# A change to a kernel

A Trainium2 kernel in Tile. Each change is traced through the code before it is run; then its result is given, and at the end why.

## The inputs

From the reference program:

~~~python
D_MODEL = 1024
BATCH = 1
SEQ = 512
DEPTH = 1
DEC_BATCH = 1
DEC_SEQ = 512
PAST_LEN = 128
N_MEM = 256
EPS = 1e-6
S5_WIDTH = D_MODEL // 2
S5_GROUP = 16
S5_GROUPS = S5_WIDTH // S5_GROUP
S5_STATE = 64
DIFF_HEADS = 4
DIFF_DH = D_MODEL // 16
DIFF_VDH = 2 * DIFF_DH
DIFF_QK_WIDTH = 2 * DIFF_HEADS * DIFF_DH
DIFF_WIDTH = DIFF_HEADS * DIFF_VDH
X_HEADS = 4
X_DH = D_MODEL // 8
X_WIDTH = X_HEADS * X_DH
BRANCH_WIDTH = D_MODEL // 2
N_BRANCH = 3
D_FF = -(-8 * D_MODEL // (3 * 256)) * 256
ROPE_THETA = 500000.0
ROPE_DIM = DIFF_DH // 4
Q_BLOCK = 128
IN_SPLITS = (S5_WIDTH,
             S5_WIDTH + DIFF_QK_WIDTH,
             S5_WIDTH + 2 * DIFF_QK_WIDTH,
             S5_WIDTH + 2 * DIFF_QK_WIDTH + DIFF_WIDTH,
             S5_WIDTH + 2 * DIFF_QK_WIDTH + DIFF_WIDTH + X_WIDTH)
IN_COLS = IN_SPLITS[-1] + N_BRANCH * D_MODEL
kernel_name = 'hybrid_s5_diffattn_memory_encoder'
~~~

## The kernel

This version passes the check below. Parts that the changes do not touch are left out, as marked.

~~~python
import math
from contextlib import ExitStack
import numpy as np
import concourse.bass as bass
import concourse.tile as tile
from concourse import mybir
from concourse._compat import with_exitstack
F32 = mybir.dt.float32
F32R = mybir.dt.float32r
I32 = mybir.dt.int32
AF = mybir.ActivationFunctionType
ALU = mybir.AluOpType
AX = mybir.AxisListType
PSUM = bass.MemoryType.PSUM
DRAM = bass.MemoryType.DRAM
P = 128
L = 512
DM = 1024
KD = DM // P
NS = 2
NT = NS * L
# ... lines 22 to 25 left out
T = 8
NC = L // T
G = 32
# ... lines 29 to 38 left out
def encoder(ctx: ExitStack, tc: tile.TileContext, a, out):
    nc = tc.nc
    V, S, PO, PE = nc.vector, nc.scalar, nc.gpsimd, nc.tensor
    cst = ctx.enter_context(tc.tile_pool(name="cst", bufs=1))
    wp = ctx.enter_context(tc.tile_pool(name="wp", bufs=2))
    rp = ctx.enter_context(tc.tile_pool(name="rp", bufs=2))
    pools = {}
    def open_tags(es, side=None, **tags):
        for tag, n in tags.items():
            pools[tag] = es.enter_context(tc.tile_pool(name=tag, bufs=n, side=side, reuse_waits="tile"))
    def open_banks(**tags):
        bank_es.close()
        for tag, n in tags.items():
            pools[tag] = bank_es.enter_context(tc.tile_pool(name=tag, bufs=n, space=PSUM, reuse_waits="tile"))
    bank_es = ExitStack()
    open_tags(ctx, ld=3)
    xp_es, phase = ExitStack(), ExitStack()
    open_tags(xp_es, side="right", xp=2 * KD)
    drp = ctx.enter_context(tc.tile_pool(name="drp", bufs=1, space=DRAM))
    def slot(tag, shape=(P, NT), dt=F32, name="sl"):
        return pools[tag].tile(list(shape), dt, tag=tag, name=name)
    def bank(tag="mm"):
        return pools[tag].tile([P, 512], F32, tag=tag, name="bk" + tag)
    def aux():
        return bank("tr")
    ident = cst.tile([P, P], F32, name="ident")
# ... lines 65 to 70 left out
    S.activation(out=ones, in_=ident, func=AF.Copy, scale=0.0, bias=1.0)
    epsc = cst.tile([P, 1], F32, name="epsc")
    V.memset(epsc, EPS)
    def vcol(name, i=0):
        o = VEC[name][0] + i
        return vec[:, o : o + 1]
    def split(hi, lo, src, scale=None):
        if scale is None:
            S.copy(hi, src)
            V.tensor_tensor(out=lo, in0=src, in1=hi.bitcast(F32), op=ALU.subtract)
        else:
            S.activation(out=hi, in_=src, func=AF.Copy, scale=scale)
            V.scalar_tensor_tensor(out=lo, in0=src, scalar=scale, in1=hi.bitcast(F32), op0=ALU.mult, op1=ALU.subtract)
    def weight(src, n=DM, tag=None):
        wf = wp.tile([P, DM], F32, tag="wf", name="wf")
        nc.sync.dma_start(wf[:, :n], src)
        wh, wl = (slot(tag, dt=F32R, name=n_) if tag else wp.tile([P, DM], F32R, tag=n_, name=n_) for n_ in ("wh", "wl"))
        split(wh[:, :n], wl[:, :n], wf[:, :n])
        return wh, wl
    def mm3(outs, wh, wl, xs, k, nk):
        ws = slice(k * P, (k + 1) * P)
        for s, (xh, xl) in enumerate(xs):
            PE.matmul(outs[s], wh[:, ws], xh, start=(k == 0), stop=False)
            PE.matmul(outs[s], wh[:, ws], xl, start=False, stop=False)
        for s, (xh, xl) in enumerate(xs):
            PE.matmul(outs[s], wl[:, ws], xh, start=False, stop=(k == nk - 1))
    def proj(src, hi, lo, nk=KD, seqs=(0, 1)):
        wh, wl = weight(src, nk * P)
        outs = [bank() for _ in seqs]
        for k in range(nk):
            mm3(outs, wh, wl, [(hi[k][:, s * L : (s + 1) * L], lo[k][:, s * L : (s + 1) * L]) for s in seqs], k, nk)
        return outs
    def sum_sq(acc, x_, first, n=L, eng=PO):
        if first:
            S.square(acc[:, :n], x_)
        else:
            sq = rp.tile([P, L], F32, tag="nsq", name="nsq", bufs=2)
            S.square(sq[:, :n], x_)
            eng.tensor_tensor(out=acc[:, :n], in0=acc[:, :n], in1=sq[:, :n], op=ALU.add)
    def new_acc():
        return rp.tile([P, L], F32, tag="acc", name="acc", bufs=2)
    def rstd(acc, n, nt=4):
        ss = aux()
        for t in range(nt):
            PE.matmul(ss[:, t : t + 1], acc[:, t * P : (t + 1) * P], onec[:, 0:1], start=(t == 0), stop=(t == nt - 1))
        rs = rp.tile([P, 4], F32, tag="rs", name="rs", bufs=4)
        S.activation(out=rs[:, :nt], in_=ss[:, :nt], func=AF.Sqrt, scale=1.0 / n, bias=epsc)
        V.reciprocal(rs[:, :nt], rs[:, :nt])
        rh, rl = (rp.tile([P, 4], F32R, tag=n_, name=n_) for n_ in ("rh", "rl"))
        split(rh[:, :nt], rl[:, :nt], rs[:, :nt])
        bc = aux()
        for i, (r_, eng) in enumerate(((rh, V), (rl, PO))):
            dg = rp.tile([P, 4, P], F32R, tag="dg", name="dg")
            eng.tensor_tensor(out=dg[:, :nt], in0=ident.unsqueeze(1).broadcast_to([P, nt, P]),
                              in1=r_[:, :nt].bitcast(F32).unsqueeze(2).broadcast_to([P, nt, P]), op=ALU.mult)
            PE.matmul(bc[:, : nt * P], ones, dg[:, :nt].rearrange("p t n -> p (t n)"), start=(i == 0), stop=(i == 1))
        return rs, bc
    open_banks(mm=4, tr=4)
    bD = drp.tile([3, 4, P, NT], F32, name="bD")
    gD = drp.tile([24, P, NT], F32, name="gD")
# ... lines 131 to 179 stand in the diff
        for _ in range(n):
            t = next(todo)
            o = proj(a["w_in"][20 + t], xh, xl)
# ... lines 183 to 194 stand in the diff
    open_tags(phase, zt=2, zy=4, zs=8)
    zh = [slot("zs", dt=F32R, name=f"zh{t}") for t in range(4)]
    zl = [slot("zs", dt=F32R, name=f"zl{t}") for t in range(4)]
    zs = []
    for t in range(4):
        ut, yt = slot("zt", [P, T, NS, NC], name="zu"), slot("zy", [P, T, NS, NC], name="zy")
        nc.sync.dma_start(ut, uD[t * P : (t + 1) * P])
        nc.sync.dma_start(yt, yD[t * P : (t + 1) * P])
        V.scalar_tensor_tensor(out=yt, in0=ut, scalar=vcol("s5_d", t), in1=yt, op0=ALU.mult, op1=ALU.add)
        S.square(ut, yt)
        V.tensor_scalar(out=ut, in0=ut, scalar1=0.044715, scalar2=1.0, op0=ALU.mult, op1=ALU.add)
        V.tensor_tensor(out=ut, in0=ut, in1=yt, op=ALU.mult)
        S.activation(out=ut, in_=ut, func=AF.Tanh, scale=math.sqrt(2.0 / math.pi))
        V.scalar_tensor_tensor(out=yt, in0=ut, scalar=1.0, in1=yt, op0=ALU.add, op1=ALU.mult)
        for s in range(NS):
            split(*(z_[t][:, s * L : (s + 1) * L].rearrange("p (j c) -> p j c", j=T) for z_ in (zh, zl)), yt[:, :, s, :], scale=0.5)
        zs.append(yt)
# ... lines 212 to 214 left out
    for t in range(4):
        o = proj(a["w_glu"][t], zh, zl, 4)
        sg = slot("zt", name="sg")
        for s in range(NS):
            S.activation(out=sg[:, s * L : (s + 1) * L], in_=o[s], func=AF.Tanh, scale=0.5, bias=bh[:, t : t + 1])
        for s in range(NS):
            g_ = sg[:, s * L : (s + 1) * L].rearrange("p (j c) -> p j c", j=T)
            V.scalar_tensor_tensor(out=g_, in0=g_, scalar=1.0, in1=zs[t][:, :, s, :], op0=ALU.add, op1=ALU.mult)
        nc.sync.dma_start(bD[0, t], sg)
    phase.close()
    def softmax_parts(pool, sc, n, scale, nm):
        nb = pool.tile([P, 1], F32, tag=nm + "nb", name="nb")
        V.tensor_reduce(out=nb, in_=sc, axis=AX.X, op=ALU.max, negate=True)
        if scale != 1.0:
            V.tensor_scalar_mul(nb, nb, scale)
        e = pool.tile([P, n], F32, tag=nm + "e", name="e")
        sm = pool.tile([P, 1], F32, tag=nm + "s", name="sm")
        S.activation(out=e, in_=sc, func=AF.Exp, bias=nb, scale=scale, accum_out=sm)
# ... lines 233 to 236 left out
    open_tags(ves, v=4)
    open_tags(phase, mkv=8)
    open_tags(mes, mt=4, mem=8)
    lp = mes.enter_context(tc.tile_pool(name="lam", bufs=1, reuse_waits="tile"))
    lv = lp.tile([P, 4, 64], F32, tag="lv", name="lv", bufs=1)
    nc.sync.dma_start(lv, a["lamv"])
    V.tensor_tensor(out=lv[:, 0:2, :], in0=lv[:, 0:2, :], in1=lv[:, 2:4, :], op=ALU.mult)
    ld = lp.tile([P, 2], F32, tag="ld", name="ld", bufs=1)
    V.tensor_reduce(out=ld, in_=lv[:, 0:2, :], axis=AX.X, op=ALU.add)
    le = exp_small(nc, lp, ld, 2)
    nlam = cst.tile([P, 1], F32, name="nlam")
    V.tensor_scalar(out=nlam, in0=le[:, 1:2], scalar1=1.0, scalar2=-LAMBDA_INIT, op0=ALU.mult, op1=ALU.add)
    V.tensor_tensor(out=nlam, in0=nlam, in1=le[:, 0:1], op=ALU.subtract)
# ... lines 250 to 253 left out
    acc = new_acc()
# ... lines 255 to 263 left out
    for h in range(4):
        wh, wl = weight(a["w_mk"][h])
# ... lines 266 to 268 left out
        if h == 0:
            mbc = slot("mt", [P, L], name="mbc")
            mrs, bc = rstd(acc, DM)
            S.copy(mbc, bc)
# ... lines 273 to 276 left out
        V.tensor_tensor(out=mf, in0=o, in1=mbc, op=ALU.mult)
        split(th, tl, mf)
        mkh.append(th)
        mkl.append(tl)
    ob = [bank() for _ in range(4)]
    for c in range(4):
        wh, wl = weight(a["w_mv"][c])
        for kk in range(2):
            kt = 2 * c + kk
            wsl = slice(kk * L, kk * L + L)
            for i in range(4):
                tk = slice(i * P, (i + 1) * P)
                PE.matmul(ob[i], mhk[kt][:, tk], wh[:, wsl], start=(kt == 0), stop=False)
                PE.matmul(ob[i], mhk[kt][:, tk], wl[:, wsl], start=False, stop=False)
                PE.matmul(ob[i], mlk[kt][:, tk], wh[:, wsl], start=False, stop=(kt == KD - 1))
    mvh, mvl = [], []
    for s in range(NS):
        vh = slot("mkv", [P, 2, L], F32R, "mvh")
        vl = slot("mkv", [P, 2, L], F32R, "mvl")
        for j in range(2):
            split(vh[:, j, :], vl[:, j, :], ob[2 * s + j], scale=mrs[:, 2 * s + j : 2 * s + j + 1])
        mvh.append(vh)
        mvl.append(vl)
    gates(NG[3])
    mes.close()
    open_banks(mm=2, sc=3, tr=2, oo=1)
    open_tags(phase, xT=4)
    xa = phase.enter_context(tc.tile_pool(name="xa", bufs=2, reuse_waits="tile"))
    res_ = ExitStack()
# ... lines 306 to 316 stand in the diff
        for s in range(NS):
            ob = [bank(), bank()]
            for kt in range(KD):
                wh, wl = ws[kt // 4]
                wsl = slice(kt % 4 * 256, kt % 4 * 256 + 256)
                for i in range(4):
                    dst = ob[i // 2][:, (i % 2) * 256 : (i % 2) * 256 + 256]
                    tk = slice(s * L + i * P, s * L + (i + 1) * P)
                    PE.matmul(dst, xh[kt][:, tk], wh[:, wsl], start=(kt == 0 and i % 2 == 0), stop=False)
                    PE.matmul(dst, xh[kt][:, tk], wl[:, wsl], start=False, stop=False)
# ... lines 327 to 333 stand in the diff
        o = proj(a["w_in"][16 + h], xh, xl)
# ... lines 335 to 343 stand in the diff
                vv = v_half(0)
            ms = slice(s * NMEM, (s + 1) * NMEM)
            pTh = slot("xT", [P, 2, L], F32R, "xpTh")
            pTl = slot("xT", [P, 2, L], F32R, "xpTl")
            for lt in range(4):
                qh, ql = (q_[:, lt * P : (lt + 1) * P] for q_ in qs[s])
                sc = bank("sc")
                PE.matmul(sc[:, :NMEM], qh, mkh[h][:, ms], start=True, stop=False)
                PE.matmul(sc[:, :NMEM], qh, mkl[h][:, ms], start=False, stop=False)
                PE.matmul(sc[:, :NMEM], ql, mkh[h][:, ms], start=False, stop=True)
                e, r = softmax_parts(xa, sc[:, :NMEM], NMEM, P ** -0.5, "x")
                V.tensor_scalar_mul(e, e, r)
                tr = aux()
                for j in range(2):
                    PE.transpose(tr[:, j * P : (j + 1) * P], e[:, j * P : (j + 1) * P], ident)
                split(pTh[:, :, lt * P : (lt + 1) * P], pTl[:, :, lt * P : (lt + 1) * P],
                      tr[:, : 2 * P].rearrange("p (j q) -> p j q", j=2))
            oo = bank("oo")
            hs = slice(h * P, (h + 1) * P)
            for j in range(2):
                PE.matmul(oo, mvh[s][:, j, hs], pTh[:, j, :], start=(j == 0), stop=False)
                PE.matmul(oo, mvh[s][:, j, hs], pTl[:, j, :], start=False, stop=False)
                PE.matmul(oo, mvl[s][:, j, hs], pTh[:, j, :], start=False, stop=(j == 1))
            osb = xa.tile([P, L], F32, tag="osb", name="xosb", bufs=1)
            S.copy(osb, oo)
            nc.sync.dma_start(bD[2, h, :, s * L : (s + 1) * L], osb)
            gates(NG_X[h][s])
    phase.close()
    open_tags(phase, v2=2, qk=7, pT=4)
    ap_ = phase.enter_context(tc.tile_pool(name="att", bufs=2, reuse_waits="tile"))
    mask = [(i + 8) if i < 8 else (i - 8 if i < 16 else i) for i in range(32)]
    LO, HI = slice(0, 64), slice(64, P)
    def qk_tile(mt, is_q):
        o = proj(a["w_in"][mt], xh, xl)
        m0, m1 = (slot("qk", [P, NT], F32R, n_) for n_ in ("m0", "m1"))
        kl = None if is_q else slot("qk", [P, NT], F32R, "kl")
# ... lines 380 to 389 stand in the diff
                    S.activation(out=m_[own, cs], in_=t1[own], func=AF.Copy, scale=0.125)
                    V.scalar_tensor_tensor(out=m_[other, cs], in0=t1[own], scalar=0.125, in1=m_[own, cs].bitcast(F32),
                                           op0=ALU.mult, op1=ALU.subtract)
                else:
                    S.copy(m_[own, cs], t1[own])
                    nc.sync.dma_start(m_[other, cs].bitcast(F32), m_[own, cs].bitcast(F32))
                    V.tensor_tensor(out=kl[own, cs], in0=t1[own], in1=m_[own, cs].bitcast(F32), op=ALU.subtract)
        return (m0, m1) if is_q else (m0, m1, kl)
    def attend(h, s, q, kk, v):
        cs = slice(s * L, (s + 1) * L)
        oo = bank("oo")
        vs = slice((h % 2) * P, (h % 2) * P + P)
        vh, vl = v
        for qh in range(2):
            pH = slot("pT", [P, 4, 2 * P], F32R, "pH")
            pL = slot("pT", [P, 4, 2 * P], F32R, "pL")
            for q2 in range(2):
                q0 = s * L + (2 * qh + q2) * P
                er = []
                for mp in range(2):
                    rows = slice(mp * 64, mp * 64 + 64)
                    sc = bank("sc")
                    PE.matmul(sc, q[mp][:, q0 : q0 + P], kk[mp][:, cs], start=True, stop=False)
                    PE.matmul(sc, q[mp][rows, q0 : q0 + P], kk[2][rows, cs], start=False, stop=True)
                    er.append(softmax_parts(ap_, sc, L, 1.0, f"d{mp}"))
# ... lines 415 to 418 left out
                tr = aux()
                for j in range(4):
                    PE.transpose(tr[:, j * P : (j + 1) * P], e0[:, j * P : (j + 1) * P], ident)
                split(pH[:, :, q2 * P : (q2 + 1) * P], pL[:, :, q2 * P : (q2 + 1) * P], tr.rearrange("p (j q) -> p j q", j=4))
            od = oo[:, qh * 2 * P : (qh + 1) * 2 * P]
            for j in range(4):
                PE.matmul(od, vh[:, j, vs], pH[:, j, :], start=(j == 0), stop=False)
# ... lines 426 to 428 left out
        S.activation(out=osb, in_=oo, func=AF.Copy, scale=g04)
        acc = new_acc()
        sum_sq(acc, oo, True)
        _, bc = rstd(acc, P)
        V.tensor_tensor(out=osb, in0=osb, in1=bc, op=ALU.mult)
# ... lines 434 to 444 left out
    def merge(n, b, ms, first=False, last=False):
        for m in ms:
            gt = slot("ld", name="gl")
# ... lines 448 to 451 left out
            for s in range(NS):
                cs = slice(s * L, (s + 1) * L)
# ... lines 454 to 492 left out
    open_tags(phase, ms=16)
    ves = ExitStack()
    open_tags(ves, z=6)
# ... lines 496 to 499 left out
    open_tags(tes, side="right", th0=2, tl0=2)
    ses = ExitStack()
    open_tags(ses, side="right", x1=4, xr=2, ts=1)
    x1D = drp.tile([KD, P, NT], F32, name="x1D")
    x1 = {}
    accs = [new_acc() for _ in range(NS)]
    def out_tile(m, s, w):
        cs = slice(s * L, (s + 1) * L)
        xr = slot("xr", [P, L], name="xr")
# ... lines 509 to 512 left out
        V.tensor_tensor(out=x1[m][:, cs], in0=ps, in1=xr, op=ALU.add)
        nc.sync.dma_start(x1D[m, :, cs], x1[m][:, cs])
        sum_sq(accs[s], x1[m][:, cs], m == 0)
    def operands(i):
        xa_, xb_ = x1[i], x1[i + 4]
        S.activation(out=xa_, in_=xa_, func=AF.Copy, scale=vcol("norm_ffn", i))
        V.tensor_scalar_mul(xb_, xb_, vcol("norm_ffn", i + 4))
        b11, b12, b21, b22 = xa_[:, 0:L], xa_[:, L:NT], xb_[:, 0:L], xb_[:, L:NT]
        t_ = slot("ts", [P, 4, L], name="ts")
        V.tensor_tensor(out=t_[:, 0], in0=b12, in1=b11, op=ALU.subtract)
        PO.tensor_tensor(out=t_[:, 2], in0=b22, in1=b12, op=ALU.subtract)
        V.tensor_tensor(out=t_[:, 1], in0=b22, in1=t_[:, 0], op=ALU.subtract)
        V.tensor_tensor(out=t_[:, 3], in0=b21, in1=t_[:, 1], op=ALU.subtract)
# ... lines 526 to 533 left out
    def weights4(i):
        a1, a2 = (wp.tile([P, DM], F32, tag="wf", name="wf") for _ in range(2))
        nc.sync.dma_start(a1, a["w_fg"][i])
        nc.sync.dma_start(a2, a["w_fu"][i])
        res = {}
        def sp(pool, src, sfx, *names):
            n = len(names) * H
            wh, wl = (pool.tile([P, DM], F32R, tag=t_ + sfx, name=t_, bufs=2) for t_ in ("wh", "wl"))
# ... lines 542 to 548 left out
        PO.tensor_tensor(out=s12[:, :H], in0=a2[:, :H], in1=a2[:, H:], op=ALU.add)
        PO.tensor_tensor(out=s12[:, H:], in0=s12[:, :H], in1=a1[:, :H], op=ALU.subtract)
        PO.tensor_tensor(out=s34[:, H:], in0=a1[:, H:], in1=s12[:, H:], op=ALU.subtract)
        PO.tensor_tensor(out=s34[:, :H], in0=a1[:, :H], in1=a2[:, :H], op=ALU.subtract)
# ... lines 553 to 565 left out
    x1[3], x1[7] = slot("x1", name="x1_3"), slot("x1", name="x1_7")
# ... lines 567 to 571 left out
    open_tags(phase, th1=2, tl1=2, ws=2)
# ... lines 573 to 578 left out
    ap2 = phase.enter_context(tc.tile_pool(name="ffn", bufs=1, reuse_waits="tile"))
# ... lines 580 to 582 left out
        wh, wl = w
# ... lines 584 to 612 left out
    for i in range(KFF):
# ... lines 614 to 619 left out
        def summed(tag, p_, other, bufs=1):
            t_ = ap2.tile([P, L], F32, tag=tag, name=tag, bufs=bufs)
# ... lines 622 to 625 left out
        if i == 0:
            for s in range(NS):
                _, bc = rstd(accs[s], DM)
# ... lines 629 to 640 left out
        for s, gf, up in ((0, gf0, up0), (1, gf1, up1)):
            cs = slice(s * L, (s + 1) * L)
# ... lines 643 to 650 left out
    open_tags(phase, yo=4)
    aes = ExitStack()
    open_tags(aes, side="right", aa=14, ab=14)
    y, y2 = [], []
    def final(acc, c0, n):
        cs = slice(c0, c0 + n)
        _, bc = rstd(acc, DM, n // P)
# ... lines 658 to 663 left out
    for bi, nb in enumerate(FBLK):
# ... lines 665 to 673 left out
        for parts in (((0, L),), ((L, L // 2),), ((L + L // 2, L // 2),)) if last else (((0, L), (L, L)),):
            acc = new_acc() if last else None
            for m in range(KD):
# ... lines 677 to 680 left out
                elif bi == 1:
                    xr = slot("ld", name="xr1")
# ... lines 683 to 694 left out
                for o_, (c, n) in zip(o, parts):
# ... lines 696 to 699 left out
                    if last:
                        sum_sq(acc, y[m][:, c : c + n], m == 0, n, V if m == KD - 1 else PO)
            if last:
                final(acc, *parts[0])
        f0 += nb
    phase.close()
    aes.close()
    bank_es.close()
# ... lines 708 to 710 left out
for _n, _c in (("norm_mix", 8), ("norm_mem", 8), ("norm_ffn", 8), ("norm_final", 8), ("s5_d", 4), ("s5_b_glu", 4),
# ... lines 712 to 714 left out
def exp_small(nc, pool, x, n):
    V = nc.vector
    def tl(nm):
        return pool.tile([P, n], F32, tag=f"ex{n}{nm}", name="ex" + nm, bufs=1)
    xc, t, k, f, p = (tl(c) for c in "xtkfp")
    V.tensor_scalar(out=xc, in0=x, scalar1=-87.0, scalar2=88.0, op0=ALU.max, op1=ALU.min)
    V.tensor_scalar(out=t, in0=xc, scalar1=1.4426950408889634, scalar2=ROUND + 127.0, op0=ALU.mult, op1=ALU.add)
    V.tensor_scalar(out=k, in0=t, scalar1=-(ROUND + 127.0), scalar2=None, op0=ALU.add)
    V.scalar_tensor_tensor(out=f, in0=k, scalar=-0.693359375, in1=xc, op0=ALU.mult, op1=ALU.add)
    V.scalar_tensor_tensor(out=f, in0=k, scalar=2.12194440e-4, in1=f, op0=ALU.mult, op1=ALU.add)
    cs = [1.0 / math.factorial(i) for i in range(1, 9)]
    V.tensor_scalar_mul(p, f, cs[7])
    for i in range(6, -1, -1):
        V.scalar_tensor_tensor(out=p, in0=p, scalar=cs[i], in1=f, op0=ALU.add, op1=ALU.mult)
    V.tensor_scalar(out=k.bitcast(I32), in0=t.bitcast(I32), scalar1=23, scalar2=None, op0=ALU.logical_shift_left)
    V.scalar_tensor_tensor(out=p, in0=p, scalar=1.0, in1=k, op0=ALU.add, op1=ALU.mult)
    V.tensor_scalar(out=t, in0=x, scalar1=-87.34, scalar2=None, op0=ALU.is_ge)
    V.tensor_tensor(out=p, in0=p, in1=t, op=ALU.mult)
    return p
def s5_gen(k):
# ... lines 735 to 751 stand in the diff
    V.tensor_tensor(out=th, in0=li, in1=step, op=ALU.mult)
    V.tensor_scalar(out=ea, in0=ea, scalar1=-87.0, scalar2=1.0 / 128.0, op0=ALU.max, op1=ALU.mult)
    E = sm("E")
    V.tensor_scalar_mul(E, ea, 1.0 / math.factorial(8))
    for i in range(7, 0, -1):
        V.scalar_tensor_tensor(out=E, in0=E, scalar=1.0 / math.factorial(i), in1=ea, op0=ALU.add, op1=ALU.mult)
    for i in range(7):
        V.scalar_tensor_tensor(out=E, in0=E, scalar=2.0, in1=E, op0=ALU.add, op1=ALU.mult)
    n_, hh = sm("n_"), sm("hh")
    V.tensor_scalar(out=n_, in0=th, scalar1=1.0 / (2.0 * math.pi), scalar2=ROUND, op0=ALU.mult, op1=ALU.add)
    V.tensor_scalar(out=n_, in0=n_, scalar1=-ROUND, scalar2=None, op0=ALU.add)
    c1 = 6.28125
    c2 = float(np.float32(np.round((2 * math.pi - c1) * 2 ** 20) / 2 ** 20))
    c3 = 2 * math.pi - c1 - c2
    V.scalar_tensor_tensor(out=hh, in0=n_, scalar=-c1, in1=th, op0=ALU.mult, op1=ALU.add)
    V.scalar_tensor_tensor(out=hh, in0=n_, scalar=-c2, in1=hh, op0=ALU.mult, op1=ALU.add)
    V.scalar_tensor_tensor(out=hh, in0=n_, scalar=-c3, in1=hh, op0=ALU.mult, op1=ALU.add)
    V.tensor_scalar_mul(hh, hh, 0.5)
    h2, sh, ch = sm("h2"), sm("sh"), sm("ch")
    V.tensor_tensor(out=h2, in0=hh, in1=hh, op=ALU.mult)
# ... lines 772 to 776 left out
        V.scalar_tensor_tensor(out=sh, in0=sh, scalar=sc[i], in1=h2, op0=ALU.add, op1=ALU.mult)
        V.scalar_tensor_tensor(out=ch, in0=ch, scalar=cc[i], in1=h2, op0=ALU.add, op1=ALU.mult)
    V.scalar_tensor_tensor(out=sh, in0=sh, scalar=1.0, in1=hh, op0=ALU.add, op1=ALU.mult)
    V.tensor_scalar(out=ch, in0=ch, scalar1=1.0, scalar2=None, op0=ALU.add)
    sn, cm = sm("sn"), sm("cm")
    V.scalar_tensor_tensor(out=sn, in0=sh, scalar=2.0, in1=ch, op0=ALU.mult, op1=ALU.mult)
    V.scalar_tensor_tensor(out=cm, in0=sh, scalar=-2.0, in1=sh, op0=ALU.mult, op1=ALU.mult)
    pr = pp.tile([P, 9, G], F32, name="pr")
    pi = pp.tile([P, 9, G], F32, name="pi")
    V.memset(pr[:, 0, :], 1.0)
    V.memset(pi[:, 0, :], 0.0)
    cp1 = sm("cp1")
    V.tensor_scalar(out=cp1, in0=cm, scalar1=1.0, scalar2=None, op0=ALU.add)
    V.scalar_tensor_tensor(out=pr[:, 1, :], in0=E, scalar=1.0, in1=cp1, op0=ALU.add, op1=ALU.mult)
    V.scalar_tensor_tensor(out=pi[:, 1, :], in0=E, scalar=1.0, in1=sn, op0=ALU.add, op1=ALU.mult)
    def cmul(eng, outr, outi, ar, ai, br, bi, t1, t2):
        eng.tensor_tensor(out=t1, in0=ar, in1=br, op=ALU.mult)
        eng.tensor_tensor(out=t2, in0=ai, in1=bi, op=ALU.mult)
        eng.tensor_tensor(out=outr, in0=t1, in1=t2, op=ALU.subtract)
        eng.tensor_tensor(out=t1, in0=ar, in1=bi, op=ALU.mult)
        eng.tensor_tensor(out=t2, in0=ai, in1=br, op=ALU.mult)
        eng.tensor_tensor(out=outi, in0=t1, in1=t2, op=ALU.add)
    ta, tb = (pp.tile([P, 512], F32, name=n_) for n_ in ("ta", "tb"))
    t84a = ta[:, : 8 * G].rearrange("p (e g) -> p e g", g=G)
    t84b = tb[:, : 8 * G].rearrange("p (e g) -> p e g", g=G)
    for n in (1, 2, 4):
        bsh = [P, n, G]
        cmul(V, pr[:, n + 1 : 2 * n + 1, :], pi[:, n + 1 : 2 * n + 1, :],
             pr[:, n : n + 1, :].broadcast_to(bsh), pi[:, n : n + 1, :].broadcast_to(bsh),
             pr[:, 1 : n + 1, :], pi[:, 1 : n + 1, :], t84a[:, :n, :], t84b[:, :n, :])
    mr, gr, gi, dn = sm("mr"), sm("gr"), sm("gi"), sm("dn")
    V.tensor_tensor(out=mr, in0=E, in1=cp1, op=ALU.mult)
    V.tensor_tensor(out=mr, in0=mr, in1=cm, op=ALU.add)
    V.tensor_tensor(out=dn, in0=lr, in1=lr, op=ALU.mult)
    V.tensor_tensor(out=gi, in0=li, in1=li, op=ALU.mult)
    V.tensor_tensor(out=dn, in0=dn, in1=gi, op=ALU.add)
    V.reciprocal(dn, dn)
# ... lines 814 to 884 stand in the diff
                    gg = g4 * 4 + g
                    PE.matmul(ps[:, g * P : (g + 1) * P], w_[:, gg * P : (gg + 1) * P], u_[:, 8 * o + gg, :], start=True, stop=True)
                pv = ps.rearrange("p (q c) -> p q c", c=NC)
# ... lines 888 to 893 stand in the diff
    for i in range(2, NC):
        p_ = sp.tile([P, 2, G * NS], F32, tag="p_", name="p_")
        q_ = sp.tile([P, 2, G * NS], F32, tag="q_", name="q_")
        V.tensor_tensor(out=p_, in0=sv[:, :, :, i - 1], in1=l8rv, op=ALU.mult)
# ... lines 898 to 954 stand in the diff
        for j in range(8):
            nc.sync.dma_start(w_[j * 16 : (j + 1) * 16], gv[:, :, (7 - j) * 16 : (7 - j) * 16 + 128])
        x2 = slot("x2", [P, 2, 8 * NS, NC], name="x2")
# ... lines 958 to 964 stand in the diff
                gg = g4 * 4 + g
                d_ = ps[:, g * P : (g + 1) * P]
                PE.matmul(d_, w_[:, gg, :], u_[:, 8 * o + gg, :], start=True, stop=False)
                PE.matmul(d_, c_r[:, gg, :], x2[:, 0, 2 * gg : 2 * gg + 2, :].rearrange("p s c -> p (s c)"), start=False, stop=False)
                PE.matmul(d_, c_n[:, gg, :], x2[:, 1, 2 * gg : 2 * gg + 2, :].rearrange("p s c -> p (s c)"), start=False, stop=True)
            S.copy(y_[:, 4 * g4 : 4 * g4 + 4, :].rearrange("p g c -> p (g c)"), ps)
        for j in range(8):
            nc.sync.dma_start(yv[j, :, gs], y_[j * 16 : (j + 1) * 16])
    yield
    rt.close()
    st.close()
def _tok(x):
    return x.reshape(NC, T, *x.shape[1:]).swapaxes(0, 1).reshape(L, *x.shape[1:])
def _mtiles(w):
    K, M = w.shape
    return np.ascontiguousarray(w.reshape(K // P, P, M // P, P).transpose(2, 1, 0, 3)).reshape(M // P, P, K)
def _moving(w, kc):
    K, N = w.shape
    return np.ascontiguousarray(w.reshape(K // (P * kc), kc, P, N).transpose(0, 2, 1, 3)).reshape(K // (P * kc), P, kc * N)
def _cols(v):
    return v.reshape(-1, P).T
def _rope():
# ... lines 987 to 990 left out
    for b in (0, 64):
        c[b : b + 8], c[b + 8 : b + 16] = cos.T, cos.T
        s[b : b + 8], s[b + 8 : b + 16] = -sin.T, sin.T
    c, s = c.astype(np.float32), s.astype(np.float32)
    return {"rope_c": c, "rope_s": s}
def layout(i):
# ... lines 997 to 999 left out
    a["xT"] = x.reshape(NS, L, KD, P).transpose(0, 3, 2, 1)
    mem = np.concatenate([i["mem_prompt"][0], i["mem_sample"][0]])
    a["memT"] = mem.reshape(2 * NMEM, KD, P).transpose(2, 1, 0)
    w = i["w_in"][0]
    a["w_in"] = _mtiles(w)
# ... lines 1005 to 1014 left out
    vecs = {"norm_mix": i["norm_mix"][0], "norm_mem": i["norm_mem"][0], "norm_ffn": i["norm_ffn"][0],
            "norm_final": i["norm_final"], "s5_d": i["s5_d"][0], "s5_b_glu": i["s5_b_glu"][0],
            "diff_subln": i["diff_subln"][0]}
    a["vecs"] = np.concatenate([_cols(vecs[n]) for n in VEC], axis=1)
    a["ident"] = np.eye(P, dtype=np.float32)
    a.update(_rope())
    lam = np.stack([i["diff_lambda_q1"][0], i["diff_lambda_q2"][0], i["diff_lambda_k1"][0], i["diff_lambda_k2"][0]])
    a["lamv"] = np.broadcast_to(lam[None], (P, 4, 64))
    dpg = lambda v: v.transpose(0, 2, 1).reshape(P, G)
    a["lam_re"] = dpg(i["s5_lambda_re"][0])
    a["lam_im"] = dpg(i["s5_lambda_im"][0])
    a["log_step"] = dpg(np.broadcast_to(i["s5_log_step"][0][:, :, None], (2, G, 64)))
# ... lines 1027 to 1033 stand in the diff
def unlayout(o):
    y = o.transpose(0, 3, 2, 1).reshape(NS, T, NC, DM).swapaxes(1, 2).reshape(NS, 1, L, DM)
    return np.ascontiguousarray(y[0]), np.ascontiguousarray(y[1])
def kernel(**inputs):
    import concourse.bacc as bacc
    from concourse.bass_utils import run_bass_kernel_spmd
    arrays = {"in_" + k_: v_ for k_, v_ in layout(inputs).items()}
    nc = bacc.Bacc("TRN2", target_bir_lowering=False, num_devices=1)
    a = {k_[3:]: nc.dram_tensor(k_, v_.shape, F32, kind="ExternalInput").ap() for k_, v_ in arrays.items()}
    out = nc.dram_tensor("out_y", (NS, P, KD, L), F32, kind="ExternalOutput").ap()
    with tile.TileContext(nc, schedule_with_timeline_sim=True) as tc:
# ... lines 1045 to 1047 left out
~~~

## The check

Each version is built for the chip and then run in the instruction-level simulator with its race detector on. The run must end, and the outputs must be finite and agree with the reference within bounds. A version can fail by a data race, a semaphore race, a deadlock, NaN or inf, wrong values, a read of memory that it has not written, or a refusal by the build. The simulator fills memory that was never written with NaN and refuses most reads of bytes that still belong to an earlier tile. Tile gives a tile its slot at its first write; tiles of one tag take their slots in the order in which the code first writes them, while other ready work may be reordered; a deadlock over slots is found when the kernel is built.

## Change 1, to the kernel above

~~~diff
--- before.py
+++ after.py
@@ -131,49 +131,41 @@
     yD = drp.tile([512, T, NS, NC], F32, name="yD")
     uD = drp.tile([512, T, NS, NC], F32, name="uD")
     kx = Ctx()
-    kx.__dict__.update(tc=tc, nc=nc, a=a, slot=slot, open_tags=open_tags, aux=aux, drp=drp, ident=ident, split=split, proj=proj,
-                      vcol=vcol, uD=uD, yD=yD)
+    kx.__dict__.update(tc=tc, nc=nc, a=a, slot=slot, open_tags=open_tags, aux=aux, drp=drp, ident=ident, vcol=vcol, uD=uD, yD=yD)
     s5 = s5_gen(kx)
-    next(s5)
-    xes = ExitStack()
-    open_tags(xes, side="right", xt=4)
     xh = [slot("xp", dt=F32R, name=f"xh{k}") for k in range(KD)]
     xl = [slot("xp", dt=F32R, name=f"xl{k}") for k in range(KD)]
-    uh = [slot("sl", dt=F32R, name=f"uh{t}") for t in range(4)]
-    ul = slot("su", [P, 4, DM], F32R, "ul")
-    xrs, xbc, accs = [], [], []
+    for s in range(NS):
+        for k in range(KD):
+            nc.sync.dma_start(xl[k].bitcast(F32)[:, s * L : (s + 1) * L], a["xT"][s, :, k, :])
+        if s == 0:
+            next(s5)
+    accs = [new_acc() for _ in range(NS)]
+    uw = [weight(a["w_in"][t]) for t in range(2)]
     for s in range(NS):
         cs = slice(s * L, (s + 1) * L)
-        acc = new_acc()
-        accs.append(acc)
-        for i in range(4):
-            xt = slot("xt", [P, 2, L], name="xt")
-            nc.sync.dma_start(xt, a["xT"][s, :, 2 * i : 2 * i + 2, :])
-            if s == 0:
-                wf = wp.tile([P, DM], F32, tag="wf", name="wf")
-                nc.sync.dma_start(wf, a["w_in"][i])
-            for j in range(2):
-                k = 2 * i + j
-                split(xh[k][:, cs], xl[k][:, cs], xt[:, j, :], scale=vcol("norm_mix", k))
-                sum_sq(acc, xt[:, j, :], k == 0)
-            if s == 0:
-                split(uh[i], ul[:, i], wf)
-    for s in range(NS):
-        cs = slice(s * L, (s + 1) * L)
-        outs = [bank() for _ in range(4)]
         for k in range(KD):
-            for t in range(4):
-                mm3([outs[t]], uh[t], ul[:, t], [(xh[k][:, cs], xl[k][:, cs])], k, KD)
-        b_ = cst.tile([P, L], F32, name=f"xbc{s}")
-        rs, bc = rstd(accs[s], DM)
-        S.copy(b_, bc)
-        xrs.append(rs)
-        xbc.append(b_)
-        for t in range(4):
-            ut = slot("ld", [P, T, NC], name="ut")
-            V.tensor_tensor(out=ut.rearrange("p j c -> p (j c)"), in0=outs[t], in1=b_, op=ALU.mult)
-            nc.sync.dma_start(uD[t * P : (t + 1) * P, :, s, :], ut)
-    xes.close()
+            sum_sq(accs[s], xl[k].bitcast(F32)[:, cs], k == 0, eng=V)
+        _, bc = rstd(accs[s], DM)
+        for k in range(KD):
+            x_ = xl[k].bitcast(F32)[:, cs]
+            V.scalar_tensor_tensor(out=x_, in0=x_, scalar=vcol("norm_mix", k), in1=bc, op0=ALU.mult, op1=ALU.mult)
+            S.copy(xh[k][:, cs], x_)
+            V.tensor_tensor(out=xl[k][:, cs], in0=x_, in1=xh[k].bitcast(F32)[:, cs], op=ALU.subtract)
+    def x_of(k, s):
+        return xh[k][:, s * L : (s + 1) * L], xl[k][:, s * L : (s + 1) * L]
+    for t2 in range(2):
+        if t2:
+            uw = [weight(a["w_in"][2 + t]) for t in range(2)]
+        us = [slot("ld", [P, T, NS, NC], name="ut") for _ in range(2)]
+        for s in range(NS):
+            for t in range(2):
+                o = bank()
+                for k in range(KD):
+                    mm3([o], *uw[t], [x_of(k, s)], k, KD)
+                S.copy(us[t][:, :, s, :], o.rearrange("p (j c) -> p j c", c=NC))
+        for t in range(2):
+            nc.sync.dma_start(uD[(2 * t2 + t) * P : (2 * t2 + t + 1) * P], us[t])
     next(s5)
     todo = iter(range(24))
     def gates(n):
@@ -183,12 +175,10 @@
             gt = slot("ld", name="gt")
             for s in range(NS):
                 cs = slice(s * L, (s + 1) * L)
-                V.tensor_tensor(out=gt[:, cs], in0=o[s], in1=xbc[s], op=ALU.mult)
-                S.activation(out=gt[:, cs], in_=gt[:, cs], func=AF.Tanh, scale=0.5)
+                S.activation(out=gt[:, cs], in_=o[s], func=AF.Tanh, scale=0.5)
             nc.sync.dma_start(gD[t], gt)
     next(s5)
     gates(NG[0])
-    next(s5)
     next(s5)
     gates(NG[1])
     next(s5, None)
@@ -306,11 +296,9 @@
     rpp = res_.enter_context(tc.tile_pool(name="rope", bufs=1, side="right", reuse_waits="tile"))
     rope = []
     for nm in ("c", "s"):
-        rs2 = [rpp.tile([P, L], F32, tag=f"r{nm}{s}", name=f"r{nm}{s}") for s in range(NS)]
-        for s in range(NS):
-            nc.sync.dma_start(rs2[s], a["rope_" + nm])
-            PO.tensor_tensor(out=rs2[s], in0=rs2[s], in1=xbc[s], op=ALU.mult)
-        rope.append(rs2)
+        r_ = rpp.tile([P, L], F32, tag=f"r{nm}", name=f"r{nm}")
+        nc.sync.dma_start(r_, a["rope_" + nm])
+        rope.append(r_)
     def v_half(hf):
         ws = [weight(a["w_v"][hf, c]) for c in range(2)]
         res = []
@@ -327,7 +315,7 @@
                     PE.matmul(dst, xl[kt][:, tk], wh[:, wsl], start=False, stop=(kt == KD - 1 and i % 2 == 1))
             vh, vl = (slot("v2" if hf == 1 and s == 0 else "v", [P, 4, 256], F32R, n_) for n_ in ("vh", "vl"))
             for t in range(4):
-                split(vh[:, t, :], vl[:, t, :], ob[t // 2][:, (t % 2) * 256 : (t % 2) * 256 + 256], scale=xrs[s][:, t : t + 1])
+                split(vh[:, t, :], vl[:, t, :], ob[t // 2][:, (t % 2) * 256 : (t % 2) * 256 + 256])
             res.append((vh, vl))
         return res
     for h in range(4):
@@ -335,9 +323,7 @@
         qs = []
         for s in range(NS):
             qh, ql = (xa.tile([P, L], F32R, tag=n_, name=n_, bufs=3) for n_ in ("qh", "ql"))
-            qf = xa.tile([P, L], F32, tag="qf", name="qf", bufs=1)
-            V.tensor_tensor(out=qf, in0=o[s], in1=xbc[s], op=ALU.mult)
-            split(qh, ql, qf)
+            split(qh, ql, o[s])
             qs.append((qh, ql))
         for s in range(NS):
             if 2 * h + s == VPOS[0]:
@@ -380,10 +366,10 @@
         for s in range(NS):
             cs = slice(s * L, (s + 1) * L)
             t1 = ap_.tile([P, L], F32, tag="t1", name="t1", bufs=1)
-            V.tensor_tensor(out=t1, in0=o[s], in1=rope[0][s], op=ALU.mult)
+            V.tensor_tensor(out=t1, in0=o[s], in1=rope[0], op=ALU.mult)
             t2 = ap_.tile([P, L], F32, tag="t2", name="t2", bufs=1)
             V.stream_shuffle(t2, o[s], mask)
-            PO.tensor_tensor(out=t2, in0=t2, in1=rope[1][s], op=ALU.mult)
+            PO.tensor_tensor(out=t2, in0=t2, in1=rope[1], op=ALU.mult)
             PO.tensor_tensor(out=t1, in0=t1, in1=t2, op=ALU.add)
             for m_, own, other in ((m0, LO, HI), (m1, HI, LO)):
                 if is_q:
@@ -735,17 +721,24 @@
     tc, nc, a, slot, aux, drp, ident = k.tc, k.nc, k.a, k.slot, k.aux, k.drp, k.ident
     V, S, PO, PE = nc.vector, nc.scalar, nc.gpsimd, nc.tensor
     st, pre, rt = ExitStack(), ExitStack(), ExitStack()
-    k.open_tags(st, sl=4, it=1, su=1)
+    k.open_tags(st, su=1)
     sp = st.enter_context(tc.tile_pool(name="s5", bufs=1, reuse_waits="tile"))
     cp = rt.enter_context(tc.tile_pool(name="s5c", bufs=1, side="right", reuse_waits="tile"))
+    k.open_tags(rt, side="right", it=3, wb=4)
     pp = pre.enter_context(tc.tile_pool(name="s5p", bufs=1, reuse_waits="tile"))
+    lr, li, ls = (pp.tile([P, G], F32, tag="m_" + n_, name=n_) for n_ in ("lr", "li", "ls"))
+    nc.sync.dma_start(lr, a["lam_re"])
+    nc.sync.dma_start(li, a["lam_im"])
+    nc.sync.dma_start(ls, a["log_step"])
+    br, bi = pp.tile([P, G, 16], F32, name="br"), pp.tile([P, G, 16], F32, name="bi")
+    cr, cn = cp.tile([P, G, 16], F32, name="cr"), cp.tile([P, G, 16], F32, name="cn")
+    nc.sync.dma_start(br, a["b_re"])
+    nc.sync.dma_start(bi, a["b_im"])
+    nc.sync.dma_start(cr, a["c_re"])
+    nc.sync.dma_start(cn, a["c_im"])
     yield
     def sm(nm, n=G):
         return pp.tile([P, n], F32, tag="m_" + nm, name=nm)
-    lr, li, ls = sm("lr"), sm("li"), sm("ls")
-    nc.sync.dma_start(lr, a["lam_re"])
-    nc.sync.dma_start(li, a["lam_im"])
-    nc.sync.dma_start(ls, a["log_step"])
     step = exp_small(nc, pp, ls, G)
     ea, th = sm("ea"), sm("th")
     V.tensor_tensor(out=ea, in0=lr, in1=step, op=ALU.mult)
@@ -814,71 +807,95 @@
     cmul(V, gi, gr, pi[:, 1, :], mr, lr, li, ta[:, :G], tb[:, :G])
     V.tensor_tensor(out=gr, in0=gr, in1=dn, op=ALU.mult)
     V.tensor_tensor(out=gi, in0=gi, in1=dn, op=ALU.mult)
-    br, bi = pp.tile([P, G, 16], F32, name="br"), pp.tile([P, G, 16], F32, name="bi")
-    cr, cn = cp.tile([P, G, 16], F32, name="cr"), cp.tile([P, G, 16], F32, name="cn")
-    nc.sync.dma_start(br, a["b_re"])
-    nc.sync.dma_start(bi, a["b_im"])
-    nc.sync.dma_start(cr, a["c_re"])
-    nc.sync.dma_start(cn, a["c_im"])
     V.tensor_scalar_mul(cn, cn, -1.0)
     b_r, b_i = cp.tile([P, G, 16], F32, name="b_r"), cp.tile([P, G, 16], F32, name="b_i")
     bs = [P, G, 16]
-    cmul(PO, b_r, b_i, br, bi, gr.unsqueeze(2).broadcast_to(bs), gi.unsqueeze(2).broadcast_to(bs),
+    cmul(V, b_r, b_i, br, bi, gr.unsqueeze(2).broadcast_to(bs), gi.unsqueeze(2).broadcast_to(bs),
          ta.rearrange("p (g h) -> p g h", h=16), tb.rearrange("p (g h) -> p g h", h=16))
-    qr = pp.tile([P, 8, G], F32, name="qr")
-    qi = pp.tile([P, 8, G], F32, name="qi")
-    for (o_, s_) in ((qr, pr), (qi, pi)):
-        V.tensor_copy(o_[0:64], s_[0:64, 7::-1, :])
-        V.tensor_copy(o_[64:128], s_[64:128, 0:8, :])
-    qtr = pp.tile([P, 8, G], F32, name="qtr")
-    qti = pp.tile([P, 8, G], F32, name="qti")
-    b8 = [P, 8, G]
-    cmul(V, qtr, qti, qr, qi, gr.unsqueeze(1).broadcast_to(b8), gi.unsqueeze(1).broadcast_to(b8), t84a, t84b)
-    qD = []
-    for nm, q_ in (("r", qtr), ("i", qti)):
-        d_ = drp.tile([8, G, P], F32, name="qD" + nm)
-        tr = aux()
-        for j in range(2):
-            PE.transpose(tr[:, j * P : (j + 1) * P], q_[:, 4 * j : 4 * j + 4, :].rearrange("p e g -> p (e g)"), ident)
-        qs = pp.tile([P, 2, P], F32, tag="qs", name="qs")
-        V.tensor_copy(qs.rearrange("p j q -> p (j q)"), tr[:, : 2 * P])
-        nc.sync.dma_start(d_.rearrange("(j e) g q -> (e g) j q", j=2), qs)
-        qD.append(d_)
+    qr, qi = cp.tile([P, 8, G], F32, name="qr"), cp.tile([P, 8, G], F32, name="qi")
     xr_, xi_ = cp.tile([P, 8, G], F32, name="xr_"), cp.tile([P, 8, G], F32, name="xi_")
-    for (o_, s_) in ((xr_, pr), (xi_, pi)):
-        V.tensor_copy(o_[0:64], s_[0:64, 1:9, :])
-        V.tensor_copy(o_[64:128], s_[64:128, 8:0:-1, :])
+    for (q_, x_, s_) in ((qr, xr_, pr), (qi, xi_, pi)):
+        S.copy(q_[0:64], s_[0:64, 7::-1, :])
+        S.copy(q_[64:128], s_[64:128, 0:8, :])
+        S.copy(x_[0:64], s_[0:64, 1:9, :])
+        S.copy(x_[64:128], s_[64:128, 8:0:-1, :])
     l8r = sp.tile([P, 2, G, NS], F32, name="l8r")
     l8i = sp.tile([P, 2, G, NS], F32, name="l8i")
     for s in range(NS):
         for ri in range(2):
-            V.tensor_copy(l8r[:, ri, :, s], pr[:, 8, :])
-        V.tensor_scalar_mul(l8i[:, 0, :, s], pi[:, 8, :], -1.0)
-        V.tensor_copy(l8i[:, 1, :, s], pi[:, 8, :])
+            S.copy(l8r[:, ri, :, s], pr[:, 8, :])
+        S.mul(l8i[:, 0, :, s], pi[:, 8, :], -1.0)
+        S.copy(l8i[:, 1, :, s], pi[:, 8, :])
+    sh4 = [P, 8, 8, 16]
+    def by_group(v, o):
+        return v[:, 8 * o : 8 * o + 8, :].unsqueeze(2).broadcast_to(sh4)
+    def by_token(v, o):
+        return v[:, :, 8 * o : 8 * o + 8].rearrange("p e g -> p g e").unsqueeze(3).broadcast_to(sh4)
+    def cprod(tag, ar, ai, xr, xi, sub):
+        o_r, o_i = slot(tag, sh4, name="cxr"), slot(tag, sh4, name="cxi")
+        for o_, x1, x2, op in ((o_r, ar, ai, ALU.subtract if sub else ALU.add), (o_i, ai, ar, ALU.add if sub else ALU.subtract)):
+            t1 = slot(tag, sh4, name="ct1")
+            V.tensor_tensor(out=t1, in0=x1, in1=xr, op=ALU.mult)
+            V.tensor_tensor(out=o_, in0=x2, in1=xi, op=ALU.mult)
+            V.tensor_tensor(out=o_, in0=t1, in1=o_, op=op)
+        return tuple(o_.rearrange("p g e h -> p (g e h)") for o_ in (o_r, o_i))
+    def input_weights(o):
+        res = []
+        for w_ in cprod("it", by_group(b_r, o), by_group(b_i, o), by_token(qr, o), by_token(qi, o), True):
+            t_ = slot("wb", [P, 8 * P], name="wb")
+            for g4 in range(2):
+                tr = aux()
+                for g in range(4):
+                    PE.transpose(tr[:, g * P : (g + 1) * P], w_[:, (4 * g4 + g) * P : (4 * g4 + g + 1) * P], ident)
+                S.copy(t_[:, g4 * 512 : g4 * 512 + 512], tr)
+            res.append(t_)
+        return res
+    wbs = [input_weights(o) for o in range(2)]
     yield
+    uv = k.uD.rearrange("(g h) j s c -> j h g (s c)", h=16)
+    u_ = slot("su", [P, G, NS * NC], name="u_")
+    for o in range(4):
+        for j in range(8):
+            nc.sync.dma_start(u_[j * 16 : (j + 1) * 16, 8 * o : 8 * o + 8], uv[j, :, 8 * o : 8 * o + 8])
+    gD = drp.tile([G, 16, 15, 16], F32, name="gD5")
+    cD = drp.tile([4, 2, P, 8 * 8 * 16], F32, name="cD")
+    def output_weights(o):
+        Orf, Onf = cprod("it", by_group(cr, o), by_group(cn, o), by_token(xr_, o), by_token(xi_, o), False)
+        nc.sync.dma_start(cD[o, 0], Orf)
+        nc.sync.dma_start(cD[o, 1], Onf)
+        for g4 in range(2):
+            hs = slice(8 * o + 4 * g4, 8 * o + 4 * g4 + 4)
+            lr48, li48 = (cp.tile([P, 4, 48], F32, tag=n_, name=n_) for n_ in ("lr48", "li48"))
+            for (d_, s_) in ((lr48, b_r), (li48, b_i)):
+                PO.memset(d_, 0.0)
+                S.copy(d_[0:64, :, 0:16], s_[0:64, hs, :])
+                S.copy(d_[64:128, :, 16:32], s_[64:128, hs, :])
+                S.copy(d_[:, :, 32:48], s_[:, hs, :])
+            gk = cp.tile([48, 4, 144], F32, tag="gk", name="gk")
+            for g2 in range(2):
+                kp = aux()
+                for g in range(2):
+                    gg = 2 * g2 + g
+                    lhr, lhi = lr48[:, gg, :], li48[:, gg, :]
+                    cols = slice((4 * g4 + gg) * P, (4 * g4 + gg + 1) * P)
+                    k1, k2 = kp[:48, g * 144 : g * 144 + P], kp[:48, g * 144 + P : (g + 1) * 144]
+                    PE.matmul(k1, lhr, Orf[:, cols], start=True, stop=False)
+                    PE.matmul(k1, lhi, Onf[:, cols], start=False, stop=True)
+                    PE.matmul(k2, lhr, cr[:, hs.start + gg, :], start=True, stop=False)
+                    PE.matmul(k2, lhi, cn[:, hs.start + gg, :], start=False, stop=True)
+                S.copy(gk[:, 2 * g2 : 2 * g2 + 2, :].rearrange("p g c -> p (g c)"), kp[:48, : 2 * 144])
+            gv = gD[hs].rearrange("g h t q -> h g (t q)")
+            nc.sync.dma_start(gv[:, :, 128:240], gk[0:16, :, 0:112])
+            nc.sync.dma_start(gv[:, :, 0:112], gk[16:32, :, 16:128])
+            nc.sync.dma_start(gv[:, :, 112:128], gk[32:48, :, 128:144])
+    output_weights(0)
+    wbs += [input_weights(o) for o in (2, 3)]
     pre.close()
     ss = st.enter_context(tc.tile_pool(name="s5s", bufs=1, reuse_waits="tile"))
     st_t = ss.tile([P, 2, G, NS, NC], F32, name="st")
-    V.memset(st_t[:, :, :, :, 0:1], 0.0)
-    uv = k.uD.rearrange("(g h) j s c -> j h g (s c)", h=16)
-    u_ = slot("su", [P, G, NS * NC], name="u_")
-    for j in range(8):
-        nc.sync.dma_start(u_[j * 16 : (j + 1) * 16], uv[j])
+    PO.memset(st_t[:, :, :, :, 0:1], 0.0)
     for o in range(4):
-        gs = slice(8 * o, 8 * o + 8)
-        Qr, Qi, Br, Bi = (slot("sl", [P, 8 * P], name=n_) for n_ in ("Qr", "Qi", "Br", "Bi"))
-        for t_, src in ((Qr, qD[0]), (Qi, qD[1])):
-            nc.sync.dma_start(t_, src[:, gs, :].rearrange("j g q -> j (g q)").unsqueeze(1).broadcast_to([8, 16, 8 * P]))
-        for t_, key in ((Br, "bt_re"), (Bi, "bt_im")):
-            nc.sync.dma_start(t_, a[key][:, gs, :].rearrange("h g q -> h (g q)").unsqueeze(0).broadcast_to([8, 16, 8 * P]))
-        t1 = slot("it", [P, 8 * P], name="it1")
-        PO.tensor_tensor(out=t1, in0=Qi, in1=Bi, op=ALU.mult)
-        V.tensor_tensor(out=Qi, in0=Qi, in1=Br, op=ALU.mult)
-        V.tensor_tensor(out=Bi, in0=Bi, in1=Qr, op=ALU.mult)
-        V.tensor_tensor(out=Bi, in0=Bi, in1=Qi, op=ALU.add)
-        V.tensor_tensor(out=Br, in0=Br, in1=Qr, op=ALU.mult)
-        PO.tensor_tensor(out=Br, in0=Br, in1=t1, op=ALU.subtract)
-        for ri, w_ in ((1, Bi), (0, Br)):
+        for ri, w_ in enumerate(wbs[o]):
             for g4 in range(2):
                 ps = aux()
                 for g in range(4):
@@ -888,6 +905,8 @@
                 dv = st_t[:, ri, 8 * o + 4 * g4 : 8 * o + 4 * g4 + 4].rearrange("p g s c -> p (g s) c")
                 S.copy(dv[0:64, :, 1:NC], pv[0:64, :, 0 : NC - 1])
                 V.tensor_copy(dv[64:128, :, NC - 1 : 0 : -1], pv[64:128, :, 1:NC])
+    for o in range(1, 4):
+        output_weights(o)
     yield
     sv = st_t.rearrange("p r g s c -> p r (g s) c")
     l8rv, l8iv = l8r.rearrange("p r g s -> p r (g s)"), l8i.rearrange("p r g s -> p r (g s)")
@@ -898,57 +917,12 @@
         V.tensor_tensor(out=q_, in0=sv[:, ::-1, :, i - 1], in1=l8iv, op=ALU.mult)
         V.tensor_tensor(out=p_, in0=p_, in1=sv[:, :, :, i], op=ALU.add)
         V.tensor_tensor(out=sv[:, :, :, i], in0=p_, in1=q_, op=ALU.add)
-    gD = drp.tile([G, 16, 15, 16], F32, name="gD5")
-    cD = drp.tile([4, 2, P, 8 * 8 * 16], F32, name="cD")
-    for o in range(4):
-        gs = slice(8 * o, 8 * o + 8)
-        sh4 = [P, 8, 8, 16]
-        C_r = cr[:, gs, :].unsqueeze(2).broadcast_to(sh4)
-        C_n = cn[:, gs, :].unsqueeze(2).broadcast_to(sh4)
-        X_r = xr_[:, :, gs].rearrange("p e g -> p g e").unsqueeze(3).broadcast_to(sh4)
-        X_i = xi_[:, :, gs].rearrange("p e g -> p g e").unsqueeze(3).broadcast_to(sh4)
-        Or, On = slot("sl", sh4, name="cxr"), slot("sl", sh4, name="cxn")
-        t1 = slot("it", sh4, name="ct1")
-        PO.tensor_tensor(out=t1, in0=C_r, in1=X_r, op=ALU.mult)
-        PO.tensor_tensor(out=Or, in0=C_n, in1=X_i, op=ALU.mult)
-        PO.tensor_tensor(out=Or, in0=t1, in1=Or, op=ALU.add)
-        t1 = slot("it", sh4, name="ct1")
-        PO.tensor_tensor(out=t1, in0=C_n, in1=X_r, op=ALU.mult)
-        PO.tensor_tensor(out=On, in0=C_r, in1=X_i, op=ALU.mult)
-        PO.tensor_tensor(out=On, in0=t1, in1=On, op=ALU.subtract)
-        Orf, Onf = Or.rearrange("p g e h -> p (g e h)"), On.rearrange("p g e h -> p (g e h)")
-        nc.sync.dma_start(cD[o, 0], Orf)
-        nc.sync.dma_start(cD[o, 1], Onf)
-        lr48, li48 = (cp.tile([P, 8, 48], F32, tag=n_, name=n_) for n_ in ("lr48", "li48"))
-        for (d_, s_) in ((lr48, b_r), (li48, b_i)):
-            PO.memset(d_, 0.0)
-            S.copy(d_[0:64, :, 0:16], s_[0:64, gs, :])
-            S.copy(d_[64:128, :, 16:32], s_[64:128, gs, :])
-            S.copy(d_[:, :, 32:48], s_[:, gs, :])
-        gk = cp.tile([48, 8, 144], F32, tag="gk", name="gk")
-        for g0 in range(0, 8, 2):
-            kp = aux()
-            for g in range(2):
-                lhr, lhi = lr48[:, g0 + g, :], li48[:, g0 + g, :]
-                cols = slice((g0 + g) * P, (g0 + g + 1) * P)
-                k1, k2 = kp[:48, g * 144 : g * 144 + P], kp[:48, g * 144 + P : (g + 1) * 144]
-                PE.matmul(k1, lhr, Orf[:, cols], start=True, stop=False)
-                PE.matmul(k1, lhi, Onf[:, cols], start=False, stop=True)
-                PE.matmul(k2, lhr, cr[:, 8 * o + g0 + g, :], start=True, stop=False)
-                PE.matmul(k2, lhi, cn[:, 8 * o + g0 + g, :], start=False, stop=True)
-            S.copy(gk[:, g0 : g0 + 2, :].rearrange("p g c -> p (g c)"), kp[:48, : 2 * 144])
-        gv = gD[gs].rearrange("g h t q -> h g (t q)")
-        nc.sync.dma_start(gv[:, :, 128:240], gk[0:16, :, 0:112])
-        nc.sync.dma_start(gv[:, :, 0:112], gk[16:32, :, 16:128])
-        nc.sync.dma_start(gv[:, :, 112:128], gk[32:48, :, 128:144])
-    yield
     rt.close()
-    k.open_tags(rt, side="right", x2=1, sw=2, sy=1)
+    k.open_tags(rt, side="right", x2=1, ow=6, sy=2)
     yv = k.yD.rearrange("(g h) j s c -> j h g (s c)", h=16)
     for o in range(4):
         gs = slice(8 * o, 8 * o + 8)
-        c_r, c_n = slot("sl", [P, 8, P], name="c_r"), slot("sl", [P, 8, P], name="c_n")
-        w_ = slot("sw", [P, 8, P], name="w_")
+        c_r, c_n, w_ = (slot("ow", [P, 8, P], name=n_) for n_ in ("c_r", "c_n", "w_"))
         nc.sync.dma_start(c_r.rearrange("p g q -> p (g q)"), cD[o, 0])
         nc.sync.dma_start(c_n.rearrange("p g q -> p (g q)"), cD[o, 1])
         gv = gD[gs].rearrange("g h t q -> h g (t q)")
@@ -958,7 +932,7 @@
         sg = st_t[:, :, gs].rearrange("p r g s c -> p r (g s) c")
         S.copy(x2[0:64], sg[0:64])
         V.tensor_copy(x2[64:128], sg[64:128, :, :, ::-1])
-        y_ = slot("sy" if o % 2 else "it", [P, 8, P], name="y_")
+        y_ = slot("sy", [P, 8, P], name="y_")
         for g4 in range(2):
             ps = aux()
             for g in range(4):
@@ -1027,7 +1001,6 @@
     for nm in ("re", "im"):
         b = i["s5_b_" + nm][0]
         a["b_" + nm] = b.transpose(0, 2, 1, 3).reshape(P, G, 16)
-        a["bt_" + nm] = b.transpose(3, 1, 0, 2).reshape(16, G, P)
         c = i["s5_c_" + nm][0]
         a["c_" + nm] = c.transpose(0, 3, 1, 2).reshape(P, G, 16)
     return {k_: np.ascontiguousarray(v_, dtype=np.float32) for k_, v_ in a.items()}
~~~

### Trace

1. Hunks in order.
 - Main body: `xt`, `uh`, `ul`, `xbc`, `xrs` go. Raw x lands in `xl`, which is normalised in place. Weights come through `weight`, and u through `ld` tiles to `uD`.
 - `gates`: no `xbc` multiply. One `next(s5)` removed.
 - Rope tables: one per name. `v_half`, `qs` and `qk_tile` lose their scale factors.
 - `s5_gen`: tags `sl` and old `it` go; `su=1`, right side `it=3, wb=4`. Loads move before the first yield. B-side weights are now built on chip by `cprod` and `input_weights` with PE transposes into `wb`. `output_weights` moves before the scan.
 - Final stage: tags `x2=1, ow=6, sy=2`. `layout` drops `bt_*`.

2. Generator stops. Printed yields: after the loads, after `wbs = [...]`, after `output_weights(1..3)`, and the last one before `rt.close()`. Calls: `next(s5)` inside `if s == 0`, one after u is written, one before `gates(NG[0])`, one before `gates(NG[1])`, then `next(s5, None)`. Those are four stops and an end. The uD writes are traced before the second call runs the `wbs` part, and `u_` is read in the third. So uD is written first in program order, and the counts agree.

3. Is x normalised once and read after? `sum_sq` reads raw `xl[k].bitcast(F32)[:, cs]` for eight k. `bc` is a PSUM operand in `V.scalar_tensor_tensor(out=x_, in0=x_, ..., in1=bc`: one PSUM tensor input and one SBUF, which the Trainium skill's PSUM page permits. `S.copy(xh...)` follows, then xl = x_ - xh in place at equal offsets. Both columns of `xl` are DMA-written by the s loop. Consumers now drop their factors: `xbc` in gates, rope and q, `xrs` in v. `_, bc` holds one `tr` bank at a time out of four. Values hold.

4. First u pass: `uw` has two weights, six `wp` tiles over three tags of two buffers. For t2=1 the new pair is written after the old pair's matmuls in program order. `us` takes two of three `ld` slots. `o` takes one of four `mm` banks and is drained by `S.copy` in the same trip. It runs through.

5. Arithmetic of `cprod`. With sub=True: o_r = ar*xr - ai*xi and o_i = ai*xr + ar*xi, the complex product. With sub=False, `cn` being negated: o_r = cr*xr + cn*xi and o_i = cn*xr - cr*xi, as the removed lines had. Columns of `w_` per group are (e h), 128 of them; transposed they become partitions j*16+h, as `u_` is filled. Values agree.

6. Slots of `it` (three). First writes: t1 (slot 0), o_r (1), second t1 (2), o_i (slot 0 once the first t1 is read). Next call: t1 takes slot 2, and o_r waits for the transposes of the old o_r. Those transposes need `tr` banks and, for the bank to be freed, a copy into `wb`. So `it` closes only if `wb` moves.

7. Does `wb` move? `k.open_tags(rt, side="right", it=3, wb=4)` gives four slots. `input_weights(o)` makes two tiles (`t_ = slot("wb", ...)`) and keeps both in `wbs`. `wbs = [input_weights(o) for o in range(2)]` fills tiles 1 to 4, so all slots are taken. Then `wbs += [input_weights(o) for o in (2, 3)]` writes tiles 5 to 8. The only readers of tiles 1 to 4 are the matmuls under `for ri, w_ in enumerate(wbs[o])`, which are written later.

8. Could those later matmuls be moved ahead, since other ready work may be reordered? Their inputs `w_` and `u_` can be ready. Their output is `ps = aux()`, a tile of tag `tr`, with four banks. Before it in code order, tag `tr` is first written by the transposes of o=2 and o=3: 2 weights x 2 halves x 2 = 8 banks. Tiles of one tag are first written in code order, so `ps` for o=0 must come after all eight.

9. By hand: in o=2, the first `tr` bank gets its four transposes. Its drain is `S.copy(t_[:, g4 * 512 : ...], tr)`, the first write to wb tile 5. That copy needs tile 1's slot. The second bank drains into tile 5 too. Banks three and four drain into tile 6. At most four banks fill. The fifth (o=3) needs one of them back, which needs tile 5 to have a slot. Tile 5 needs the matmuls on tile 1, and these need `ps`, at least the ninth bank in line. The chain is a closed cycle: wb5 -> matmul on wb1 -> ps -> earlier tr -> copy into wb5. No schedule escapes it while tag order is kept.

10. Is something met before, such as space? In bytes at the fullest moment:
 - xp 65536, it 12288, wb 16384
 - s5c 8192 + 4096 + 1536 + 2304 = 16128
 - ld 12288, wp 24576, rp 4096 + 4096 + 4096 + 320 = 12608
 - su 16384, s5 2048, st 32768

 Sum 211008. The limit of about 208 KiB leaves about 1,800 for `cst`: ident 512, ones 512, vec about 200 and some [P,1] columns. Some `cst` lines are left out; what is printed fits.

11. Remaining places. `lr48` at four groups is indexed `gg` 0 to 3, with `cols` from 4*g4+gg, in range. `kp` uses 288 columns of one bank, and its groups start and finish one after another. `gk` rows 0:48 are written whole before the DMAs. `ow=6` holds two trips of three and `sy=2` two. GpSimd touches only SBUF in the new `PO.memset` lines. `S.mul` and `S.copy` with reversed e only read `pr`/`pi`. None of these fails.

12. Weighing: arithmetic, operands and generator stops hold; space is tight but closes on the printed lines. The `wb` count of four against eight tiles held before the first reader, joined to the `tr` order, is certain on every schedule and would be found while the kernel is built. The forecast is a deadlock over slots.

Verdict before the run: it deadlocks (chance of passing: 6 in 100).

### Result

The version deadlocked.

~~~text
DeadlockException: Deadlock detected!
Tile lr48_1103 (needed by I-1105, InstMemset from kernel.py::870) is waiting for a slot of tag 'lr48' (without tag= or offset=, a tile's tag is its name) of pool 's5c' (bufs=1); all of that tag's slots are held by lr48_1069.
Tile li48_1104 (needed by I-1109, InstMemset from kernel.py::870) is waiting for a slot of tag 'li48' (without tag= or offset=, a tile's tag is its name) of pool 's5c' (bufs=1); all of that tag's slots are held by li48_1070.
Tile wb_877 (needed by I-883, InstTensorCopy from kernel.py::850) is waiting for a slot of tag 'wb' (without tag= or offset=, a tile's tag is its name) of pool 'wb' (bufs=4); all of that tag's slots are held by wb_690, wb_703, wb_726, wb_739.
Tile bktr_914 (needed by I-915, InstMatmult from kernel.py::849) is waiting for a slot of tag 'tr' of pool 'tr' (bufs=4); all of that tag's slots are held by bktr_878, bktr_884, bktr_891, bktr_897.
Tile cxr_1057 (needed by I-1061, InstTensorTensor from kernel.py::839) is waiting for a slot of tag 'it' of pool 'it' (bufs=3); all of that tag's slots are held by ct1_1059, cxi_904, cxr_903.
Tile wh_3192 (needed by I-3194, InstTensorCopy from kernel.py::79) is waiting for a slot of tag 'wh' (without tag= or offset=, a tile's tag is its name) of pool 'wp' (bufs=2); all of that tag's slots are held by wh_3116, wh_3154.
Tile wf_3371 (needed by I-3372, InstDMACopy from kernel.py::86) is waiting for a slot of tag 'wf' (without tag= or offset=, a tile's tag is its name) of pool 'wp' (bufs=2); all of that tag's slots are held by wf_3190, wf_3228.
Tile mt_3359 (needed by I-3360, InstDMACopy from kernel.py::247) is waiting for a slot of tag 'ld' of pool 'ld' (bufs=3); all of that tag's slots are held by mt_3325, mt_3335, mt_3347.
If the tiles on a line above must be live at the same time, raise bufs= for their tag or give some of them another tag.
  line 1017, in kernel: with tile.TileContext(nc, schedule_with_timeline_sim=True) as tc:
~~~

## Why change 1 failed

Another version passed the same check. Against the failing version (the hunks that bear on the fault; 2 others are left out):

~~~diff
--- before.py
+++ after.py
@@ -889,7 +894,6 @@
             nc.sync.dma_start(gv[:, :, 0:112], gk[16:32, :, 16:128])
             nc.sync.dma_start(gv[:, :, 112:128], gk[32:48, :, 128:144])
     output_weights(0)
-    wbs += [input_weights(o) for o in (2, 3)]
     pre.close()
     ss = st.enter_context(tc.tile_pool(name="s5s", bufs=1, reuse_waits="tile"))
     st_t = ss.tile([P, 2, G, NS, NC], F32, name="st")
@@ -905,6 +909,8 @@
                 dv = st_t[:, ri, 8 * o + 4 * g4 : 8 * o + 4 * g4 + 4].rearrange("p g s c -> p (g s) c")
                 S.copy(dv[0:64, :, 1:NC], pv[0:64, :, 0 : NC - 1])
                 V.tensor_copy(dv[64:128, :, NC - 1 : 0 : -1], pv[64:128, :, 1:NC])
+        if o < 2:
+            wbs.append(input_weights(2 + o))
     for o in range(1, 4):
         output_weights(o)
     yield
~~~

`wb=4` gives the tag four slots. `input_weights` makes two `wb` tiles per call and keeps both in `wbs`, so `wbs = [input_weights(o) for o in range(2)]` holds all four: wb_690, wb_703, wb_726, wb_739. The failing line `wbs += [input_weights(o) for o in (2, 3)]` needs four more before the code writes their only readers, the matmuls under `for ri, w_ in enumerate(wbs[o])`.

Those matmuls cannot be moved ahead, because their output `ps = aux()` is a `tr` tile, and tiles of one tag are first written in code order. The transposes for o=2 fill the four `tr` banks: bktr_878, bktr_884, bktr_891, bktr_897. The copy I-883 that would drain the first writes wb_877, which has no slot. bktr_914, the fifth of the eight banks, waits behind them, and `ps` comes after it. The cycle is: `wb` slot, matmul on wb_690, `ps`, earlier `tr` banks, copy into wb_877.

The rule comes from the check's text on slots and first-write order; the message shows both tags full. The `it`, `lr48`, `li48`, `wh`, `wf` and `ld` lines are likely downstream.

The repair deletes that line and puts `wbs.append(input_weights(2 + o))` after the matmuls of `o`. wbs[0] is then read before wbs[2] is written, and wbs[1] before wbs[3]. This cures the cycle; four slots suffice.

On a chip. The build stops while the instructions are being ordered, so no program exists and nothing reaches a chip.

The trace in hindsight. The forecast was right, by the real cause. Steps 7 to 9 decided it: step 7 counted eight `wb` tiles against four slots, step 8 closed the escape by reordering through the order of `tr`, and step 9 walked the banks. The message confirms the walk: four `tr` banks held, wb_877 waiting as tile 5, bktr_914 as the fifth bank.

Recounted: 2 weights x 2 halves x 2 gives 8 banks, and the bytes of step 10 add up to 211008, with about 1,800 left.

Step 10 leaned on left-out `cst` lines and said so. The result settles the deadlock; values and races of the failing version were not run. No second fault was named.

To carry over. When tile-making calls are hoisted above the loop that reads their tiles, count the tiles alive before the first reader against `bufs`. Then check whether the reader's own output shares a tag, here `tr`, with the hoisted producers, since that order stops it from moving ahead.
